# A change to a kernel

A Trainium2 kernel in Tile for eight cores. Each change is traced through the code before it is run; then its result is given, and at the end why.

## The inputs

From the reference program:

~~~python
D_MODEL = 1024
BATCH = 1
SEQ = 512
DEPTH = 1
DEC_BATCH = 1
DEC_SEQ = 512
PAST_LEN = 128
MIX_W = D_MODEL
POOL_W = MIX_W // 2
POOL_WINDOWS = (2, 4, 8, 16)
N_POOL_GROUPS = len(POOL_WINDOWS)
POOL_GC = POOL_W // N_POOL_GROUPS
N_HEADS = 8
QK_NOPE = 64
QK_ROPE = 32
QK_DIM = QK_NOPE + QK_ROPE
V_DIM = 64
ATT_W = N_HEADS * V_DIM
Q_LORA = 384
KV_LORA = 256
ROPE_BASE = 10000.0
Q_BLOCK = 128
ATTN_SCALE = 1.0 / math.sqrt(QK_DIM)
IN_W = POOL_W + Q_LORA + KV_LORA + QK_ROPE
D_FF = int(math.ceil(D_MODEL * 8 / 3 / 256) * 256)
PLE_DIM = 256
EPS = 1e-6
kernel_name = "hybrid_pool_mla_encoder"
_drawn_inputs = setup_float32
def setup_float32(seed: int = 0) -> dict:
    key = jax.random.key(0)
    ks = jax.random.split(key, 24)
    f = jnp.float32
    def nrm(k, shape, fan_in):
        return jax.random.normal(k, shape, f) * (fan_in ** -0.5)
    def gain(k, shape):
        return 1.0 + 0.1 * jax.random.normal(k, shape, f)
    L = DEPTH
    return {
        "x_prompt": jax.random.normal(ks[0], (BATCH, SEQ, D_MODEL), f),
        "x_sample": jax.random.normal(ks[1], (DEC_BATCH, DEC_SEQ, D_MODEL), f),
        "p_prompt": jax.random.normal(ks[2], (DEPTH, BATCH, SEQ, PLE_DIM), f),
        "p_sample": jax.random.normal(ks[3], (DEPTH, DEC_BATCH, DEC_SEQ, PLE_DIM), f),
        "ln1": gain(ks[4], (L, D_MODEL)),
        "w_in": nrm(ks[5], (L, D_MODEL, IN_W), D_MODEL),
        "w_pool": nrm(ks[6], (L, N_POOL_GROUPS, POOL_GC, POOL_GC), POOL_GC),
        "pool_scale": gain(ks[7], (L, POOL_W)),
        "q_a_norm": gain(ks[8], (L, Q_LORA)),
        "w_qb": nrm(ks[9], (L, Q_LORA, N_HEADS * QK_DIM), Q_LORA),
        "kv_a_norm": gain(ks[10], (L, KV_LORA)),
        "w_kvb": nrm(ks[11], (L, KV_LORA, N_HEADS * (QK_NOPE + V_DIM)), KV_LORA),
        "q_norm": gain(ks[12], (L, QK_DIM)),
        "k_norm": gain(ks[13], (L, QK_DIM)),
        "w_o": nrm(ks[14], (L, MIX_W, D_MODEL), MIX_W),
        "ln2": gain(ks[15], (L, D_MODEL)),
        "w_gate": nrm(ks[16], (L, D_MODEL, D_FF), D_MODEL),
        "w_up": nrm(ks[17], (L, D_MODEL, D_FF), D_MODEL),
        "w_down": nrm(ks[18], (L, D_FF, D_MODEL), D_FF),
        "ple_norm": gain(ks[19], (L, D_MODEL)),
        "w_ple_gate": nrm(ks[20], (L, D_MODEL, D_MODEL), D_MODEL),
        "w_ple_proj": nrm(ks[21], (L, PLE_DIM, D_MODEL), PLE_DIM),
    }
def setup_float32(seed=0):
    import zlib
    import numpy as np
    out = dict(_drawn_inputs(seed))
    spreads = {}
    factors = {'q_a_norm': 8.0,
     'kv_a_norm': 6.068,
     'q_norm': 8.0,
     'k_norm': 8.0,
     'ple_norm': 19.616,
     'pool_scale': 3.946,
     'ln2': 2.917}
    for name, (base, spread) in spreads.items():
        noise = np.random.default_rng([zlib.crc32(name.encode()), seed]).standard_normal(out[name].shape)
        drawn = base * np.exp(spread * noise) if base else spread * noise
        out[name] = __import__('jax').numpy.asarray(drawn.astype(out[name].dtype))
    for name, factor in factors.items():
        out[name] = (out[name] * factor).astype(out[name].dtype)
    return out
def setup_inputs():
    return {k: jnp.asarray(v).astype(jnp.bfloat16) for k, v in setup_float32(0).items()}
~~~

## The kernel

This version passes the check below. Parts that the changes do not touch are left out, as marked.

~~~python
import math
import numpy as np
import concourse.bass as bass
import concourse.tile as tile
from concourse import mybir
from concourse.libnrt import (
    PhysicalAddress,
    get_dma_mask_from_physical,
    logical_to_physical_core_id,
)
BF = mybir.dt.bfloat16
HF = mybir.dt.float16
F32 = mybir.dt.float32
AF = mybir.ActivationFunctionType
OP = mybir.AluOpType
AX = mybir.AxisListType
ET = mybir.EngineType
D = 1024
FH = 1408
NF = FH // 128
EPS = 1e-6
SCALE = 1.0 / math.sqrt(96.0)
SEQ = 512
WINDOWS = (2, 4, 8, 16)
# ... lines 25 to 59 left out
def _peer(arm, rank):
    lg = arm.logical - arm.logical % 8 + rank
    ph = logical_to_physical_core_id(lg, arm.node_id_4, trn_type="TRN2")
    pa = PhysicalAddress.from_phys(ph)
    return pa, get_dma_mask_from_physical(arm.pa.phys, ph)
def kernel(tc: tile.TileContext, ins: dict, outs: list) -> None:
# ... lines 66 to 73 left out
    with (
        tc.sbuf_pool(name="sb", bufs=1) as sb,
        tc.tile_pool(name="wk", bufs=2) as wk,
        tc.tile_pool(name="psa", bufs=1, space=bass.MemoryType.PSUM) as psa,
        tc.tile_pool(name="psb", bufs=7, space=bass.MemoryType.PSUM) as psb,
        tc.manual_schedule(),
    ):
        T = lambda shape, dt, name: sb.tile(shape, dt, name=name)
        def sm(name, shape=(128, 512), dt=F32):
            return psb.tile(list(shape), dt, name=name, tag="sm")
        ident = T([128, 128], BF, "ident")
# ... lines 85 to 91 left out
        w_in = sb.tile([128, 8, 1184], BF, name="w_in", tag="w_in")
# ... lines 93 to 95 left out
        w_o = sb.tile([128, 8, D], BF, name="w_o", tag="w_o")
        w_g = T([128, 8, FH], BF, "w_g")
        w_u = T([128, 8, FH], BF, "w_u")
        w_pp = T([128, 2, D], BF, "w_pp")
        gqr = T([128, 2, 32], BF, "gqr")
        kT = T([97, 8, 128], HF, "kT")
        kT_o = T([97, 3, 8, 128], HF, "kT_o")
        va = T([128, 8, 65], BF, "va")
        va_o = T([128, 3, 8, 65], BF, "va_o")
        u = T([128, 512], BF, "u")
        edge = T([128, 512], BF, "edge")
        u2T = T([128, 8, 128], BF, "u2T")
        u2T_o = T([128, 8, 128], BF, "u2T_o")
        R = T([128, 128], F32, "R")
        R_o = T([128, 128], F32, "R_o")
        part = T([128, D], BF, "part")
        part_o = T([128, D], BF, "part_o")
        res = T([128, D], BF, "res")
        g_all = T([128, 8, D], BF, "g_all")
# ... lines 115 to 123 left out
        G = T([96, 1], F32, "G")
        nc.vector.memset(G[:], 1.0)
        nc.vector.memset(kT_o[96:97], 1.0)
        scratch = psa.tile([128, 512], F32, name="scratch")
        def warm(n, cols=512):
            for _ in range(n):
                nc.tensor.matmul(scratch[:, :cols], lhsT=zero[:, 0:128], rhs=zero[:, :cols], start=True, stop=True)
        with tc.collective(
            replica_groups=[list(range(8))],
            shared_outs=[kT_o[0:96], va_o[:], edge[0:32], u2T_o[:], R_o[:], part_o[:], g_all[:]],
            sems=14,
        ) as cc:
            SYNC = mybir.DependencyInfo(mybir.DependencyClass.Sync, mybir.DependencyReason.DATA)
            stream = []
            def load(dst, src, depth=4):
                i = nc.sync.dma_start(out=dst, in_=src)
                if len(stream) >= depth:
                    tc.add_manual_dep(i.ins, stream[-depth].name, SYNC, reason="weight stream")
                stream.append(i.ins)
# ... lines 143 to 181 left out
            for i in range(2):
                load(w_pp[:, i : i + 1], w_pp_v[:, i : i + 1], 3)
            for i in range(8):
                load(w_o[:, i : i + 1], w_o_v[:, i : i + 1], 3)
            w_g_v = ins["w_gate"][0].rearrange("(c p) n -> p c n", p=128)
            w_u_v = ins["w_up"][0].rearrange("(c p) n -> p c n", p=128)
            for a in range(0, FH, 256):
                b = min(a + 256, FH)
                for wt, wv in ((w_g, w_g_v), (w_u, w_u_v)):
                    for h in range(0, 8, 4):
                        load(wt[:, h : h + 4, a:b], wv[:, h : h + 4, a:b], 3)
            w_d = sb.tile([128, NF, D], BF, name="w_d", tag="w_in")
            w_d_v = ins["w_down"][0].rearrange("(c p) n -> p c n", p=128)
            for f in range(NF):
                load(w_d[:, f : f + 1], w_d_v[:, f : f + 1])
            w_pg = sb.tile([128, 8, D], BF, name="w_pg", tag="w_o")
            w_pg_v = ins["w_ple_gate"][0].rearrange("(c p) n -> p c n", p=128)
            for i in range(8):
                load(w_pg[:, i : i + 1], w_pg_v[:, i : i + 1])
            nc.scalar.preload_act_table_set("natural_log_exp_and_others")
            ones = T([128, 128], F32, "ones")
            nc.gpsimd.memset(ones[:], 1.0)
# ... lines 204 to 208 left out
            nc.vector.tensor_copy(out=ident_h[:], in_=ident[:])
            ident_f = T([128, 128], F32, "ident_f")
            nc.gpsimd.tensor_copy(out=ident_f[:], in_=ident[:])
            def rstd(ss, n, name):
                l = T([128, 1], F32, name + "_l")
                o = T([128, 1], F32, name)
                m = T([128, 1], F32, name + "_m")
                nc.scalar.activation(out=l[:], in_=ss, func=AF.Ln, scale=1.0 / n, bias=eps[:])
                nc.scalar.activation(out=o[:], in_=l[:], func=AF.Exp, scale=-0.5)
                nc.gpsimd.tensor_scalar(out=m[:], in0=l[:], scalar1=-0.5, scalar2=None, op0=OP.mult)
                return o, m
            def sumsq(src, n, name, scale=1.0):
                junk = wk.tile([128, n], BF, name=name + "_j", tag="junk")
                ss = T([128, 1], F32, name + "_ss")
                nc.scalar.activation(out=junk[:], in_=src, func=AF.Square, scale=scale, accum_out=ss[:])
                return ss
# ... lines 225 to 229 left out
            def gains_a():
                nc.tensor.transpose(gps[:, :8], ga[:8, :], ident[:8, :8])
                nc.vector.tensor_copy(out=gT[0][:, :8], in_=gps[:, :8])
            xT = T([128, 8, 128], HF, "xT")
            def evac_gain(dst, ps, nm, a, b):
                g = gcols(nm, a, b).unsqueeze(2).broadcast_to([128, b - a, 128])
                nc.vector.tensor_tensor(out=dst[:, a:b, :], in0=ps, in1=g, op=OP.mult)
# ... lines 237 to 244 left out
            evac_gain(xT, xps[0][:], "ln1", 0, 4)
            evac_gain(xT, xps[1][:, 0:2], "ln1", 4, 6)
            ssx = sumsq(x[:], D, "x")
            r1, _ = rstd(ssx[:], D, "r1")
            for c in (6, 7):
                nc.scalar.activation(out=xT[:, c, :], in_=xps[2][:, c - 6, :], func=AF.Copy, scale=gcol("ln1", c))
            def win(ps, cols, cs):
                a, b = cols
                for c in cs:
                    nc.tensor.matmul(ps[:, : b - a], lhsT=xT[:, c, :], rhs=w_in[:, c, a:b], start=c == 0, stop=c == 7)
            def scaled(ps, n, name):
                cn = T([128, n], HF, name + "_n")
                nc.vector.tensor_scalar(out=cn[:], in0=ps[:, :n], scalar1=r1[:], scalar2=None, op0=OP.mult)
                return cn
            def latent_T(cn, n, name, gain):
                k = n // 128
                tp = sm(f"{name}_t", (128, 4, 128), HF)
                for c in range(k):
                    nc.tensor.transpose(tp[:, c, :], cn[:, c * 128 : (c + 1) * 128], ident_h[:])
                cT = T([128, k, 128], HF, name + "_T")
                evac_gain(cT, tp[:, :k], gain, 0, k)
                return cT
            warm(3, 256)
            KV, Q, PL = (896, 1184), (512, 896), (0, 512)
# ... lines 269 to 290 left out
                    )
            kvh = [kvp[j][:].rearrange("p (h d) -> p h d", d=128) for j in range(2)]
            win(zq, Q, (4, 5, 6, 7))
            tabs = []
            for i in range(2):
                tb = T([128, 2, 32], F32, f"tab{i}")
                nc.gpsimd.tensor_tensor(
                    out=tb[:], in0=rope_t[:], in1=gqr[:, i, :].unsqueeze(1).broadcast_to([128, 2, 32]), op=OP.mult
                )
                tabs.append(tb)
            tabq, tabk = tabs
            ktmp = T([128, 2, 32], F32, "ktmp")
            nc.gpsimd.tensor_tensor(out=ktmp[:], in0=kr[:].unsqueeze(1).broadcast_to([128, 2, 32]), in1=tabk[:], op=OP.mult)
            krope = T([128, 2, 16], F32, "krope")
            nc.gpsimd.tensor_tensor(out=krope[:], in0=ktmp[:, :, 0:16], in1=ktmp[:, :, 16:32], op=OP.add)
            kbias = T([128, 1], F32, "kbias")
            nc.gpsimd.tensor_scalar(out=kbias[:], in0=sskr[:], scalar1=EPS, scalar2=None, op0=OP.add)
            def headsq(srcs, d, name, scale):
                out = []
                sqs = []
                for j, src in enumerate(srcs):
                    sq = wk.tile([128, 4, 96], BF, name=f"{name}_sq{j}", tag="hsq")
# ... lines 313 to 335 left out
            def k_half(j):
                hs = slice(4 * j, 4 * j + 4)
                rks, rko = rk[j]
                nc.gpsimd.tensor_tensor(
                    out=k_sb[:, hs, 64:96], in0=krf, in1=rko[:].unsqueeze(2).broadcast_to([128, 4, 32]), op=OP.mult
                )
                nc.vector.tensor_tensor(
                    out=k_sb[:, hs, 0:64], in0=kvh[j][:, :, 0:64], in1=rks[:].unsqueeze(2).broadcast_to([128, 4, 64]), op=OP.mult
                )
            def heads_T(j, src, name):
                ps = sm(f"{name}{j}", (96, 4, 128), HF)
                for h in range(4):
                    nc.tensor.transpose(ps[:, h, :], src[:, 4 * j + h, :], ident_h[:])
                return ps
            k_half(0)
            cqT = latent_T(cqn, 384, "cq", "q_a_norm")
            k_half(1)
            ssq_ = sumsq(zq[:, :384], 384, "cq", scale=r1[:])
            rsq, mq = rstd(ssq_[:], 384, "rsq")
            for j in range(2):
                nc.scalar.activation(out=va[:, 4 * j : 4 * j + 4, 0:64], in_=kvh[j][:, :, 64:128], func=AF.Copy, scale=rskv[:])
            kt0 = heads_T(0, k_sb, "kTp")
            nc.vector.tensor_copy(out=kT[0:96, 0:4, :], in_=kt0[:])
            gps3 = sm("gpsc", (128, 32), BF)
            nc.tensor.transpose(gps3[:, :at], gb[:at, :], ident[:at, :at])
            qp = [sm(f"qp{j}") for j in range(2)]
            def queries(j):
                for c in range(3):
                    nc.tensor.matmul(
                        qp[j][:, 0:384], lhsT=cqT[:, c, :], rhs=w_qb[:, c, 384 * j : 384 * j + 384], start=c == 0, stop=c == 2
                    )
            queries(0)
            kt1 = heads_T(1, k_sb, "kTp")
            nc.vector.tensor_copy(out=kT[0:96, 4:8, :], in_=kt1[:])
            queries(1)
            zp = sm("zp")
            win(zp, PL, range(6))
            s_k, s_v, s_e, s_u, s_r, s_p, *s_out = cc.sems
            def send(arm, items, sem):
                tr = []
                for to, lim, pieces in items:
                    pa, mask = _peer(arm, to)
                    mask &= lim
                    for d, s in pieces:
                        tr.append(
                            bass.RemoteDMATransfer(
                                dma_engine_mask=mask,
                                srcs=[s],
                                dsts=[bass.Dst(d, rid=pa.rid, pnc=pa.pnc, write_sem=sem.sem)],
                            )
                        )
                cc.remote_dma_fused(tr)
            def share(arm, r, dst, src, sem):
                n = 96 if src is kT else 128
                send(arm, [(r ^ j, m, [(dst[0:n, j - 1], src[0:n])]) for j, m in ((2, 0x5555), (3, 0xAAAA))], sem)
                send(arm, [(r ^ 1, 0xFFFF, [(dst[0:n, 0], src[0:n])])], sem)
            for arm in tc.SwitchCoreId([ET.Pool]):
                r = arm.logical % 8
                share(arm, r, kT_o, kT, s_k)
                share(arm, r, va_o, va, s_v)
            cc.wait_inc(s_k, 32, acquire=[kT_o[0:96]])
            cc.wait_inc(s_v, 32, acquire=[va_o[:]])
            qh = [qp[j][:, 0:384].rearrange("p (h d) -> p h d", d=96) for j in range(2)]
            nq = rows["q_norm"][1]
# ... lines 400 to 407 left out
            for j in range(2):
                sq = wk.tile([128, 4, 96], BF, name=f"q_sq{j}", tag="hsq")
# ... lines 410 to 414 left out
            def rotate(j):
                qtmp = wk.tile([128, 4, 2, 32], F32, name=f"qtmp{j}", tag="qtmp")
# ... lines 417 to 453 left out
            for arm in tc.SwitchCoreId([ET.Pool]):
# ... lines 455 to 460 left out
                send(arm, items, s_e)
            cc.wait_inc(s_e, 16, acquire=[edge[0:32]])
            proj = T([128, 2, 512], HF, "proj")
            def ple_proj(j):
                for c in range(2):
                    nc.tensor.matmul(
                        scratch[:], lhsT=pT[:, c, :], rhs=w_pp[:, c, 512 * j : 512 * j + 512], start=c == 0, stop=c == 1
                    )
                nc.scalar.activation(out=proj[:, j, :], in_=scratch[:], func=AF.Copy, scale=0.5)
            yT = T([128, 8, 128], BF, "yT")
            ya = T([128, 8, 64], BF, "ya")
            yaf = ya[:].rearrange("p h d -> p (h d)")
            opt = {}
            pts = {}
            def scores(h):
                sp = sm(f"sp{h}")
                nc.tensor.matmul(sp[:, 0:128], lhsT=qT[0:96, h, :], rhs=kT[0:96, h, :], start=True, stop=True)
                nc.tensor.matmul(sp[:, 128:512], lhsT=qT[0:96, h, :], rhs=kT_o[0:96, :, h, :], start=True, stop=True)
                nc.vector.tensor_reduce(out=nmz[h % 3][:, 96:97], in_=sp[:], axis=AX.X, op=OP.max, negate=True)
            def negmax(h):
                rp = scratch[0:97, 128 * (h % 2) : 128 * (h % 2) + 128]
                nc.tensor.matmul(rp, lhsT=nmz[h % 3][:], rhs=ident[:], start=True, stop=True)
                nc.scalar.activation(out=qT[96:97, h, :], in_=scratch[96:97, 128 * (h % 2) : 128 * (h % 2) + 128], func=AF.Copy)
            def probs(h):
                st = sm(f"st{h}", (128, 4, 128))
                for s in range(4):
                    kk = kT[:, h, :] if s == 0 else kT_o[:, s - 1, h, :]
                    nc.tensor.matmul(st[:, s, :], lhsT=kk, rhs=qT[:, h, :], start=True, stop=True)
                pt = wk.tile([128, 4, 128], BF, name=f"pt{h}", tag="pt")
                nc.scalar.activation(out=pt[:], in_=st[:], func=AF.Exp, scale=SCALE)
                pts[h] = pt
            def values(h):
                hh, i = divmod(h, 4)
                if i == 0:
                    opt[hh] = sm(f"op{hh}", (128, 4, 65))
                for s in range(4):
                    vv = va[:, h, :] if s == 0 else va_o[:, s - 1, h, :]
                    nc.tensor.matmul(opt[hh][:, i, :], lhsT=pts[h][:, s, :], rhs=vv, start=s == 0, stop=s == 3)
            def normalise(hh):
                rc = wk.tile([128, 4, 1], F32, name=f"rc{hh}", tag="rc")
                nc.vector.reciprocal(out=rc[:], in_=opt[hh][:, :, 64:65])
                nc.vector.tensor_tensor(
                    out=ya[:, 4 * hh : 4 * hh + 4, :],
                    in0=opt[hh][:, :, 0:64],
                    in1=rc[:].broadcast_to([128, 4, 64]),
                    op=OP.mult,
                )
            def heads_out(hh):
                yap = sm(f"yap{hh}", (128, 2, 128), BF)
                for c in range(2):
                    cc_ = 2 * hh + c
                    nc.tensor.transpose(yap[:, c, :], yaf[:, 128 * cc_ : 128 * cc_ + 128], ident[:])
                nc.vector.tensor_copy(out=yT[:, 4 + 2 * hh : 6 + 2 * hh, :], in_=yap[:])
            def pool_mean():
                mp = sm("mp", (128, 4, 128))
                for g in range(4):
                    gs = slice(128 * g, 128 * g + 128)
                    nc.tensor.matmul(mp[:, g, :], lhsT=u[:, gs], rhs=band[:, g, :], start=True, stop=False)
                    nc.tensor.matmul(mp[:, g, :], lhsT=edge[:, gs], rhs=halo[:, g, :], start=False, stop=True)
                mT = T([128, 4, 128], BF, "mT")
                nc.vector.tensor_copy(out=mT[:], in_=mp[:])
                return mT
            def pool_out(mT):
                yp = sm("yp", (128, 4, 128))
                for g in range(4):
                    nc.tensor.matmul(yp[:, g, :], lhsT=w_pool[:, g, :], rhs=mT[:, g, :], start=True, stop=True)
                nc.vector.tensor_tensor(
                    out=yT[:, 0:4, :],
                    in0=yp[:],
                    in1=gcols("pool_scale", 0, 4).unsqueeze(2).broadcast_to([128, 4, 128]),
                    op=OP.mult,
                )
            def out_proj(cs, j):
                js_ = slice(512 * j, 512 * j + 512)
                for c in cs:
                    nc.tensor.matmul(hp1[j][:], lhsT=yT[:, c, :], rhs=w_o[:, c, js_], start=False, stop=c == 7)
            for h in range(10):
                if h < 8:
                    scores(h)
                if 2 <= h:
                    negmax(h - 2)
                if 3 <= h:
                    probs(h - 3)
                if 4 <= h:
                    values(h - 4)
                if h == 7:
                    mT = pool_mean()
                    normalise(0)
                if h == 9:
                    pool_out(mT)
            probs(7)
            values(6)
            heads_out(0)
            out_proj(range(4), 0)
            values(7)
            normalise(1)
            nc.scalar.preload_act_table_set("silu_and_others")
            hp1[1] = sm("hp11")
            nc.tensor.matmul(hp1[1][:], lhsT=ident[:], rhs=x[:, 512:1024], start=True, stop=False)
            out_proj(range(4), 1)
            pT = T([128, 2, 128], BF, "pT")
            ptp = sm("ptp", (128, 2, 128), BF)
            for c in range(2):
                nc.tensor.transpose(ptp[:, c, :], p[:, 128 * c : 128 * c + 128], ident[:])
            nc.scalar.activation(out=pT[:], in_=ptp[:], func=AF.Copy)
            heads_out(1)
            out_proj((4, 5), 0)
            out_proj((4, 5), 1)
            out_proj((6, 7), 0)
            out_proj((6, 7), 1)
            h1 = T([128, D], HF, "h1")
            ss2 = T([128, 2], F32, "ss2")
            def square(src, j, ss, scale):
                junk = wk.tile([128, 512], BF, name=f"{ss.name}_j{j}", tag="junk2")
                nc.scalar.activation(
                    out=junk[:], in_=src[:, 512 * j : 512 * j + 512], func=AF.Square, scale=scale, accum_out=ss[:, j : j + 1]
                )
            def rsqrt(ss, e, name):
                a = T([128, 1], F32, name + "_a")
                o = T([128, 1], F32, name)
                b = T([128, 1], F32, name + "_b")
                nc.gpsimd.tensor_scalar(out=a[:], in0=ss[:, 0:1], scalar1=e, scalar2=None, op0=OP.add)
                nc.gpsimd.tensor_tensor(out=b[:], in0=ss[:, 1:2], in1=a[:], op=OP.add)
                nc.gpsimd.tensor_tensor(out=o[:], in0=b[:], in1=mhalf[:], op=OP.pow)
                return o
            def transposed(src, dst, gain, a, name):
                ps = sm(f"{name}{a}", (128, 2, 128), HF)
                for c in range(2):
                    nc.tensor.transpose(ps[:, c, :], src[:, 128 * (a + c) : 128 * (a + c) + 128], ident_h[:])
                if a % 4:
                    for c in range(2):
                        nc.scalar.activation(out=dst[:, a + c, :], in_=ps[:, c, :], func=AF.Copy, scale=gcol(gain, a + c))
                else:
                    g = gcols(gain, a, a + 2).unsqueeze(2).broadcast_to([128, 2, 128])
                    nc.vector.tensor_tensor(out=dst[:, a : a + 2, :], in0=ps[:], in1=g, op=OP.mult)
            def h1_half(j):
                js = 512 * j
                nc.vector.tensor_copy(out=h1[:, js : js + 256], in_=hp1[j][:, 0:256])
                nc.scalar.activation(out=h1[:, js + 256 : js + 512], in_=hp1[j][:, 256:512], func=AF.Copy)
                transposed(h1, u2T, "ln2", 4 * j, "u2t")
                transposed(h1, u2T, "ln2", 4 * j + 2, "u2t")
            h1_half(0)
            ple_proj(0)
            hid = [T([128, NF, 128], BF, f"hid{s}") for s in range(2)]
            sides = ((u2T, R), (u2T_o, R_o))
            def ffn_matmuls(s, pst, w, f, i, cs, one):
                fs = slice(128 * f, 128 * f + 128)
                for c in cs:
                    nc.tensor.matmul(
                        pst[:, i, :],
                        lhsT=w[:, c, fs],
                        rhs=sides[s][0][:, c, :],
                        start=c == 0 and (i == 0 or one),
                        stop=c == 7 and (i == 3 or one),
                    )
            def ffn_act(s, a, b, gp, up):
                n = b - a
                gr = wk.tile([128, 4, 128], F32, name=f"gr{s}{a}", tag="gr")
# ... lines 619 to 621 left out
                sl = wk.tile([128, 4, 128], BF, name=f"sl{s}{a}", tag="sl")
# ... lines 623 to 631 left out
                ffn_act(s, a, b, gp, up)
            gp = sm("gp00", (128, 4, 128))
            up = sm("up00", (128, 4, 128))
            for f in range(4):
                ffn_matmuls(0, gp, w_g, f, f, range(4), False)
                ffn_matmuls(0, up, w_u, f, f, range(4), False)
                if f == 0:
                    h1_half(1)
                if f == 1:
                    ple_proj(1)
            for j in range(2):
                square(h1, j, ss2, D**-0.5)
            rr = rsqrt(ss2, EPS, "rr")
            diag = T([128, 128], F32, "diag")
            nc.vector.tensor_scalar(out=diag[:], in0=ident_f[:], scalar1=rr[:], scalar2=None, op0=OP.mult)
            for arm in tc.SwitchCoreId([ET.Pool]):
                send(arm, [(arm.logical % 8 ^ 1, 0xFFFF, [(u2T_o[:], u2T[:])])], s_u)
            for f in range(4):
                ffn_matmuls(0, gp, w_g, f, f, range(4, 8), False)
                ffn_matmuls(0, up, w_u, f, f, range(4, 8), False)
            nc.tensor.matmul(scratch[:, 0:128], lhsT=ones[:], rhs=diag[:], start=True, stop=True)
            nc.scalar.activation(out=R[:], in_=scratch[:, 0:128], func=AF.Copy)
            for arm in tc.SwitchCoreId([ET.Pool]):
                send(arm, [(arm.logical % 8 ^ 1, 0xFFFF, [(R_o[:], R[:])])], s_r)
            cc.wait_inc(s_u, 16, acquire=[u2T_o[:]])
            cc.wait_inc(s_r, 16, acquire=[R_o[:]])
            ffn_act(0, 0, 4, gp, up)
            ffn_group(1, 0)
# ... lines 660 to 663 left out
            def down(hd, dst, j, fs=range(NF)):
                for f in fs:
                    nc.tensor.matmul(
                        dst, lhsT=hd[:, f, :], rhs=w_d[:, f, 512 * j : 512 * j + 512], start=f == 0, stop=f == NF - 1
                    )
# ... lines 669 to 672 left out
            for arm in tc.SwitchCoreId([ET.Pool]):
                r = arm.logical % 8
                send(arm, [(r ^ 1, 0xFFFF, [(part_o[:], part[:])])], s_p)
            cc.wait_inc(s_p, 16, acquire=[part_o[:]])
            h2 = T([128, D], HF, "h2")
            hb = T([128, D], F32, "hb")
            base = T([128, D], HF, "base")
            ssp = T([128, 2], F32, "ssp")
            nT = T([128, 8, 128], BF, "nT")
            dp0 = [sm(f"dp0{j}") for j in range(2)]
            down(hid[0], dp0[0][:], 0)
            for j in range(2):
                js = slice(512 * j, 512 * j + 512)
                nc.vector.scalar_tensor_tensor(
                    out=hb[:, js], in0=part_o[:, js], scalar=rr[:], in1=h1[:, js], op0=OP.mult, op1=OP.add
                )
            def residual(j):
                js = slice(512 * j, 512 * j + 512)
                nc.vector.scalar_tensor_tensor(
                    out=h2[:, js], in0=dp0[j][:], scalar=rr[:], in1=hb[:, js], op0=OP.mult, op1=OP.add
                )
            residual(0)
            down(hid[0], dp0[1][:], 1, range(5))
            for a in (0, 2):
                transposed(h2, nT, "ple_norm", a, "plt")
            square(h2, 0, ssp, 2.0 * D**-0.5)
            down(hid[0], dp0[1][:], 1, range(5, NF))
            residual(1)
            nc.gpsimd.tensor_tensor(out=base[:, 0:512], in0=h2[:, 0:512], in1=proj[:, 0, :], op=OP.add)
            square(h2, 1, ssp, 2.0 * D**-0.5)
            pg = [sm(f"plg{q}", (128, 256)) for q in range(4)]
            def gate(q, cs):
                for c in cs:
                    nc.tensor.matmul(
                        pg[q][:], lhsT=nT[:, c, :], rhs=w_pg[:, c, 256 * q : 256 * q + 256], start=c == 0, stop=c == 7
                    )
            gate(0, range(2))
            for a in (4, 6):
                transposed(h2, nT, "ple_norm", a, "plt")
            rp_half = rsqrt(ssp, 4.0 * EPS, "rph")
            nc.gpsimd.tensor_tensor(out=base[:, 512:1024], in0=h2[:, 512:1024], in1=proj[:, 1, :], op=OP.add)
            gate(0, range(2, 4))
            gate(1, range(4))
            projf = proj[:].rearrange("p a b -> p (a b)")
            for q in range(4):
                gate(q, range(4, 8) if q < 2 else range(8))
                qs = slice(256 * q, 256 * q + 256)
                th = wk.tile([128, 256], HF, name=f"th{q}", tag="th")
                nc.scalar.activation(out=th[:], in_=pg[q][:], func=AF.Tanh, scale=rp_half[:])
                nc.vector.tensor_tensor(out=th[:], in0=th[:], in1=projf[:, qs], op=OP.mult)
                nc.vector.tensor_tensor(out=res[:, qs], in0=th[:], in1=base[:, qs], op=OP.add)
            for arm in tc.SwitchCoreId([ET.Pool, ET.SP]):
                r = arm.logical % 8
                for q in range(4):
# ... lines 727 to 731 left out
                        continue
                    o0, o1 = (outs[i][0].rearrange("(r p) d -> p r d", p=128) for i in range(2))
                    nc.sync.dma_start(out=o0[:, 0, qs], in_=res[:, qs])
                    cc.wait_inc(far, 4 * 8, acquire=[g_all[:, 4:8, qs]])
                    nc.sync.dma_start(out=o1[:, :, qs], in_=g_all[:, 4:8, qs])
                    cc.wait_inc(near, 3 * 16, acquire=[g_all[:, 1:4, qs]])
                    nc.sync.dma_start(out=o0[:, 1:4, qs], in_=g_all[:, 1:4, qs])
~~~

## The check

Each version is built for the chip and then run in the instruction-level simulator with its race detector on. The run must end, and the outputs must be finite and agree with the reference within bounds. A version can fail by a data race, a semaphore race, a deadlock, NaN or inf, wrong values, a read of memory that it has not written, or a refusal by the build. The simulator fills memory that was never written with NaN and refuses most reads of bytes that still belong to an earlier tile. Tile gives a tile its slot at its first write; tiles of one tag take their slots in the order in which the code first writes them, while other ready work may be reordered; a deadlock over slots is found when the kernel is built.

## Change 1, to the kernel above

~~~diff
--- before.py
+++ after.py
@@ -131,7 +131,7 @@
         with tc.collective(
             replica_groups=[list(range(8))],
             shared_outs=[kT_o[0:96], va_o[:], edge[0:32], u2T_o[:], R_o[:], part_o[:], g_all[:]],
-            sems=14,
+            sems=16,
         ) as cc:
             SYNC = mybir.DependencyInfo(mybir.DependencyClass.Sync, mybir.DependencyReason.DATA)
             stream = []
@@ -182,22 +182,16 @@
             for i in range(2):
                 load(w_pp[:, i : i + 1], w_pp_v[:, i : i + 1], 3)
             for i in range(8):
-                load(w_o[:, i : i + 1], w_o_v[:, i : i + 1], 3)
+                load(w_o[:, i : i + 1], w_o_v[:, i : i + 1], 3 if i < 4 else 4)
             w_g_v = ins["w_gate"][0].rearrange("(c p) n -> p c n", p=128)
             w_u_v = ins["w_up"][0].rearrange("(c p) n -> p c n", p=128)
-            for a in range(0, FH, 256):
+            def load_ffn(a):
                 b = min(a + 256, FH)
                 for wt, wv in ((w_g, w_g_v), (w_u, w_u_v)):
                     for h in range(0, 8, 4):
-                        load(wt[:, h : h + 4, a:b], wv[:, h : h + 4, a:b], 3)
-            w_d = sb.tile([128, NF, D], BF, name="w_d", tag="w_in")
-            w_d_v = ins["w_down"][0].rearrange("(c p) n -> p c n", p=128)
-            for f in range(NF):
-                load(w_d[:, f : f + 1], w_d_v[:, f : f + 1])
-            w_pg = sb.tile([128, 8, D], BF, name="w_pg", tag="w_o")
-            w_pg_v = ins["w_ple_gate"][0].rearrange("(c p) n -> p c n", p=128)
-            for i in range(8):
-                load(w_pg[:, i : i + 1], w_pg_v[:, i : i + 1])
+                        load(wt[:, h : h + 4, a:b], wv[:, h : h + 4, a:b])
+            load_ffn(0)
+            load_ffn(256)
             nc.scalar.preload_act_table_set("natural_log_exp_and_others")
             ones = T([128, 128], F32, "ones")
             nc.gpsimd.memset(ones[:], 1.0)
@@ -209,13 +203,14 @@
             nc.vector.tensor_copy(out=ident_h[:], in_=ident[:])
             ident_f = T([128, 128], F32, "ident_f")
             nc.gpsimd.tensor_copy(out=ident_f[:], in_=ident[:])
-            def rstd(ss, n, name):
+            def rstd(ss, n, name, scaled=True):
                 l = T([128, 1], F32, name + "_l")
                 o = T([128, 1], F32, name)
-                m = T([128, 1], F32, name + "_m")
+                m = T([128, 1], F32, name + "_m") if scaled else None
                 nc.scalar.activation(out=l[:], in_=ss, func=AF.Ln, scale=1.0 / n, bias=eps[:])
                 nc.scalar.activation(out=o[:], in_=l[:], func=AF.Exp, scale=-0.5)
-                nc.gpsimd.tensor_scalar(out=m[:], in0=l[:], scalar1=-0.5, scalar2=None, op0=OP.mult)
+                if scaled:
+                    nc.gpsimd.tensor_scalar(out=m[:], in0=l[:], scalar1=-0.5, scalar2=None, op0=OP.mult)
                 return o, m
             def sumsq(src, n, name, scale=1.0):
                 junk = wk.tile([128, n], BF, name=name + "_j", tag="junk")
@@ -245,7 +240,7 @@
             evac_gain(xT, xps[0][:], "ln1", 0, 4)
             evac_gain(xT, xps[1][:, 0:2], "ln1", 4, 6)
             ssx = sumsq(x[:], D, "x")
-            r1, _ = rstd(ssx[:], D, "r1")
+            r1 = rstd(ssx[:], D, "r1", False)[0]
             for c in (6, 7):
                 nc.scalar.activation(out=xT[:, c, :], in_=xps[2][:, c - 6, :], func=AF.Copy, scale=gcol("ln1", c))
             def win(ps, cols, cs):
@@ -291,20 +286,18 @@
                     )
             kvh = [kvp[j][:].rearrange("p (h d) -> p h d", d=128) for j in range(2)]
             win(zq, Q, (4, 5, 6, 7))
-            tabs = []
-            for i in range(2):
-                tb = T([128, 2, 32], F32, f"tab{i}")
+            kbias = T([128, 1], F32, "kbias")
+            nc.gpsimd.tensor_scalar(out=kbias[:], in0=sskr[:], scalar1=EPS, scalar2=None, op0=OP.add)
+            tabq, tabk = (T([128, 2, 32], F32, f"tab{i}") for i in range(2))
+            def table(tb, i):
                 nc.gpsimd.tensor_tensor(
                     out=tb[:], in0=rope_t[:], in1=gqr[:, i, :].unsqueeze(1).broadcast_to([128, 2, 32]), op=OP.mult
                 )
-                tabs.append(tb)
-            tabq, tabk = tabs
+            table(tabk, 1)
             ktmp = T([128, 2, 32], F32, "ktmp")
             nc.gpsimd.tensor_tensor(out=ktmp[:], in0=kr[:].unsqueeze(1).broadcast_to([128, 2, 32]), in1=tabk[:], op=OP.mult)
             krope = T([128, 2, 16], F32, "krope")
             nc.gpsimd.tensor_tensor(out=krope[:], in0=ktmp[:, :, 0:16], in1=ktmp[:, :, 16:32], op=OP.add)
-            kbias = T([128, 1], F32, "kbias")
-            nc.gpsimd.tensor_scalar(out=kbias[:], in0=sskr[:], scalar1=EPS, scalar2=None, op0=OP.add)
             def headsq(srcs, d, name, scale):
                 out = []
                 sqs = []
@@ -350,10 +343,12 @@
             k_half(0)
             cqT = latent_T(cqn, 384, "cq", "q_a_norm")
             k_half(1)
+            table(tabq, 0)
             ssq_ = sumsq(zq[:, :384], 384, "cq", scale=r1[:])
             rsq, mq = rstd(ssq_[:], 384, "rsq")
             for j in range(2):
                 nc.scalar.activation(out=va[:, 4 * j : 4 * j + 4, 0:64], in_=kvh[j][:, :, 64:128], func=AF.Copy, scale=rskv[:])
+            warm(1, 256)
             kt0 = heads_T(0, k_sb, "kTp")
             nc.vector.tensor_copy(out=kT[0:96, 0:4, :], in_=kt0[:])
             gps3 = sm("gpsc", (128, 32), BF)
@@ -364,14 +359,15 @@
                     nc.tensor.matmul(
                         qp[j][:, 0:384], lhsT=cqT[:, c, :], rhs=w_qb[:, c, 384 * j : 384 * j + 384], start=c == 0, stop=c == 2
                     )
+            warm(1, 384)
             queries(0)
             kt1 = heads_T(1, k_sb, "kTp")
             nc.vector.tensor_copy(out=kT[0:96, 4:8, :], in_=kt1[:])
             queries(1)
             zp = sm("zp")
             win(zp, PL, range(6))
-            s_k, s_v, s_e, s_u, s_r, s_p, *s_out = cc.sems
-            def send(arm, items, sem):
+            s_k, s_v, s_e, s_u, s_r, s_p, l_k, l_v, *s_out = cc.sems
+            def send(arm, items, sem, done=None):
                 tr = []
                 for to, lim, pieces in items:
                     pa, mask = _peer(arm, to)
@@ -384,15 +380,17 @@
                                 dsts=[bass.Dst(d, rid=pa.rid, pnc=pa.pnc, write_sem=sem.sem)],
                             )
                         )
-                cc.remote_dma_fused(tr)
-            def share(arm, r, dst, src, sem):
+                cc.remote_dma_fused(tr, local_sem=done)
+            def share(arm, r, dst, src, sem, done):
                 n = 96 if src is kT else 128
-                send(arm, [(r ^ j, m, [(dst[0:n, j - 1], src[0:n])]) for j, m in ((2, 0x5555), (3, 0xAAAA))], sem)
-                send(arm, [(r ^ 1, 0xFFFF, [(dst[0:n, 0], src[0:n])])], sem)
+                send(arm, [(r ^ j, m, [(dst[0:n, j - 1], src[0:n])]) for j, m in ((2, 0x5555), (3, 0xAAAA))], sem, done)
+                send(arm, [(r ^ 1, 0xFFFF, [(dst[0:n, 0], src[0:n])])], sem, done)
             for arm in tc.SwitchCoreId([ET.Pool]):
                 r = arm.logical % 8
-                share(arm, r, kT_o, kT, s_k)
-                share(arm, r, va_o, va, s_v)
+                share(arm, r, kT_o, kT, s_k, l_k)
+                share(arm, r, va_o, va, s_v, l_v)
+                cc.wait_inc(l_k, 32, acquire_for_writing=[kT[0:96]])
+                cc.wait_inc(l_v, 32, acquire_for_writing=[va[:]])
             cc.wait_inc(s_k, 32, acquire=[kT_o[0:96]])
             cc.wait_inc(s_v, 32, acquire=[va_o[:]])
             qh = [qp[j][:, 0:384].rearrange("p (h d) -> p h d", d=96) for j in range(2)]
@@ -462,11 +460,12 @@
             cc.wait_inc(s_e, 16, acquire=[edge[0:32]])
             proj = T([128, 2, 512], HF, "proj")
             def ple_proj(j):
+                prp = sm(f"prp{j}")
                 for c in range(2):
                     nc.tensor.matmul(
-                        scratch[:], lhsT=pT[:, c, :], rhs=w_pp[:, c, 512 * j : 512 * j + 512], start=c == 0, stop=c == 1
+                        prp[:], lhsT=pT[:, c, :], rhs=w_pp[:, c, 512 * j : 512 * j + 512], start=c == 0, stop=c == 1
                     )
-                nc.scalar.activation(out=proj[:, j, :], in_=scratch[:], func=AF.Copy, scale=0.5)
+                nc.scalar.activation(out=proj[:, j, :], in_=prp[:], func=AF.Copy, scale=0.5)
             yT = T([128, 8, 128], BF, "yT")
             ya = T([128, 8, 64], BF, "ya")
             yaf = ya[:].rearrange("p h d -> p (h d)")
@@ -478,9 +477,9 @@
                 nc.tensor.matmul(sp[:, 128:512], lhsT=qT[0:96, h, :], rhs=kT_o[0:96, :, h, :], start=True, stop=True)
                 nc.vector.tensor_reduce(out=nmz[h % 3][:, 96:97], in_=sp[:], axis=AX.X, op=OP.max, negate=True)
             def negmax(h):
-                rp = scratch[0:97, 128 * (h % 2) : 128 * (h % 2) + 128]
+                rp = (scratch if h % 2 else sm(f"nr{h}"))[0:97, 0:128]
                 nc.tensor.matmul(rp, lhsT=nmz[h % 3][:], rhs=ident[:], start=True, stop=True)
-                nc.scalar.activation(out=qT[96:97, h, :], in_=scratch[96:97, 128 * (h % 2) : 128 * (h % 2) + 128], func=AF.Copy)
+                nc.scalar.activation(out=qT[96:97, h, :], in_=rp[96:97, :], func=AF.Copy)
             def probs(h):
                 st = sm(f"st{h}", (128, 4, 128))
                 for s in range(4):
@@ -518,12 +517,15 @@
                     nc.tensor.matmul(mp[:, g, :], lhsT=u[:, gs], rhs=band[:, g, :], start=True, stop=False)
                     nc.tensor.matmul(mp[:, g, :], lhsT=edge[:, gs], rhs=halo[:, g, :], start=False, stop=True)
                 mT = T([128, 4, 128], BF, "mT")
+                return mp, mT
+            def pool_proj(mean):
+                mp, mT = mean
                 nc.vector.tensor_copy(out=mT[:], in_=mp[:])
-                return mT
-            def pool_out(mT):
                 yp = sm("yp", (128, 4, 128))
                 for g in range(4):
                     nc.tensor.matmul(yp[:, g, :], lhsT=w_pool[:, g, :], rhs=mT[:, g, :], start=True, stop=True)
+                return yp
+            def pool_out(yp):
                 nc.vector.tensor_tensor(
                     out=yT[:, 0:4, :],
                     in0=yp[:],
@@ -534,37 +536,46 @@
                 js_ = slice(512 * j, 512 * j + 512)
                 for c in cs:
                     nc.tensor.matmul(hp1[j][:], lhsT=yT[:, c, :], rhs=w_o[:, c, js_], start=False, stop=c == 7)
-            for h in range(10):
-                if h < 8:
-                    scores(h)
+            pT = T([128, 2, 128], BF, "pT")
+            for h in range(8):
+                scores(h)
+                if h == 1:
+                    ptp = sm("ptp", (128, 2, 128), BF)
+                    for c in range(2):
+                        nc.tensor.transpose(ptp[:, c, :], p[:, 128 * c : 128 * c + 128], ident[:])
+                    nc.scalar.activation(out=pT[:], in_=ptp[:], func=AF.Copy)
+                    warm(2, 256)
                 if 2 <= h:
                     negmax(h - 2)
                 if 3 <= h:
                     probs(h - 3)
                 if 4 <= h:
                     values(h - 4)
-                if h == 7:
+                if h == 6:
                     mT = pool_mean()
-                    normalise(0)
-                if h == 9:
-                    pool_out(mT)
+            normalise(0)
+            negmax(6)
+            probs(5)
+            values(4)
+            negmax(7)
+            yp = pool_proj(mT)
+            probs(6)
+            values(5)
+            pool_out(yp)
             probs(7)
+            heads_out(0)
+            ple_proj(0)
             values(6)
-            heads_out(0)
+            hp1[1] = sm("hp11")
+            nc.tensor.matmul(hp1[1][:], lhsT=ident[:], rhs=x[:, 512:1024], start=True, stop=False)
             out_proj(range(4), 0)
             values(7)
             normalise(1)
             nc.scalar.preload_act_table_set("silu_and_others")
-            hp1[1] = sm("hp11")
-            nc.tensor.matmul(hp1[1][:], lhsT=ident[:], rhs=x[:, 512:1024], start=True, stop=False)
             out_proj(range(4), 1)
-            pT = T([128, 2, 128], BF, "pT")
-            ptp = sm("ptp", (128, 2, 128), BF)
-            for c in range(2):
-                nc.tensor.transpose(ptp[:, c, :], p[:, 128 * c : 128 * c + 128], ident[:])
-            nc.scalar.activation(out=pT[:], in_=ptp[:], func=AF.Copy)
+            out_proj((4, 5), 0)
             heads_out(1)
-            out_proj((4, 5), 0)
+            ple_proj(1)
             out_proj((4, 5), 1)
             out_proj((6, 7), 0)
             out_proj((6, 7), 1)
@@ -583,24 +594,36 @@
                 nc.gpsimd.tensor_tensor(out=b[:], in0=ss[:, 1:2], in1=a[:], op=OP.add)
                 nc.gpsimd.tensor_tensor(out=o[:], in0=b[:], in1=mhalf[:], op=OP.pow)
                 return o
-            def transposed(src, dst, gain, a, name):
+            def transposed(src, dst, gain, a, name, eng, n=2):
                 ps = sm(f"{name}{a}", (128, 2, 128), HF)
-                for c in range(2):
+                for c in range(n):
                     nc.tensor.transpose(ps[:, c, :], src[:, 128 * (a + c) : 128 * (a + c) + 128], ident_h[:])
-                if a % 4:
-                    for c in range(2):
+                if eng is nc.scalar:
+                    for c in range(n):
                         nc.scalar.activation(out=dst[:, a + c, :], in_=ps[:, c, :], func=AF.Copy, scale=gcol(gain, a + c))
                 else:
-                    g = gcols(gain, a, a + 2).unsqueeze(2).broadcast_to([128, 2, 128])
-                    nc.vector.tensor_tensor(out=dst[:, a : a + 2, :], in0=ps[:], in1=g, op=OP.mult)
-            def h1_half(j):
-                js = 512 * j
-                nc.vector.tensor_copy(out=h1[:, js : js + 256], in_=hp1[j][:, 0:256])
-                nc.scalar.activation(out=h1[:, js + 256 : js + 512], in_=hp1[j][:, 256:512], func=AF.Copy)
-                transposed(h1, u2T, "ln2", 4 * j, "u2t")
-                transposed(h1, u2T, "ln2", 4 * j + 2, "u2t")
-            h1_half(0)
-            ple_proj(0)
+                    g = gcols(gain, a, a + n).unsqueeze(2).broadcast_to([128, n, 128])
+                    nc.vector.tensor_tensor(out=dst[:, a : a + n, :], in0=ps[:, :n], in1=g, op=OP.mult)
+            for i in range(2):
+                nc.vector.tensor_copy(out=h1[:, 256 * i : 256 * i + 256], in_=hp1[0][:, 256 * i : 256 * i + 256])
+            for i in range(2):
+                nc.scalar.activation(
+                    out=h1[:, 512 + 256 * i : 768 + 256 * i], in_=hp1[1][:, 256 * i : 256 * i + 256], func=AF.Copy
+                )
+            for a, eng in ((0, nc.vector), (2, nc.vector), (4, nc.scalar), (6, nc.scalar)):
+                transposed(h1, u2T, "ln2", a, "u2t", eng)
+            for arm in tc.SwitchCoreId([ET.Pool]):
+                send(arm, [(arm.logical % 8 ^ 1, 0xFFFF, [(u2T_o[:], u2T[:])])], s_u)
+            for a in range(512, FH, 256):
+                load_ffn(a)
+            w_d = sb.tile([128, NF, D], BF, name="w_d", tag="w_in")
+            w_d_v = ins["w_down"][0].rearrange("(c p) n -> p c n", p=128)
+            for f in range(NF):
+                load(w_d[:, f : f + 1], w_d_v[:, f : f + 1])
+            w_pg = sb.tile([128, 8, D], BF, name="w_pg", tag="w_o")
+            w_pg_v = ins["w_ple_gate"][0].rearrange("(c p) n -> p c n", p=128)
+            for i in range(8):
+                load(w_pg[:, i : i + 1], w_pg_v[:, i : i + 1])
             hid = [T([128, NF, 128], BF, f"hid{s}") for s in range(2)]
             sides = ((u2T, R), (u2T_o, R_o))
             def ffn_matmuls(s, pst, w, f, i, cs, one):
@@ -632,23 +655,15 @@
                 ffn_act(s, a, b, gp, up)
             gp = sm("gp00", (128, 4, 128))
             up = sm("up00", (128, 4, 128))
-            for f in range(4):
-                ffn_matmuls(0, gp, w_g, f, f, range(4), False)
-                ffn_matmuls(0, up, w_u, f, f, range(4), False)
-                if f == 0:
-                    h1_half(1)
-                if f == 1:
-                    ple_proj(1)
+            for cs in ((0, 1), (2, 3), (4, 5), (6, 7)):
+                for f in range(4):
+                    ffn_matmuls(0, gp, w_g, f, f, cs, False)
+                    ffn_matmuls(0, up, w_u, f, f, cs, False)
             for j in range(2):
                 square(h1, j, ss2, D**-0.5)
             rr = rsqrt(ss2, EPS, "rr")
             diag = T([128, 128], F32, "diag")
             nc.vector.tensor_scalar(out=diag[:], in0=ident_f[:], scalar1=rr[:], scalar2=None, op0=OP.mult)
-            for arm in tc.SwitchCoreId([ET.Pool]):
-                send(arm, [(arm.logical % 8 ^ 1, 0xFFFF, [(u2T_o[:], u2T[:])])], s_u)
-            for f in range(4):
-                ffn_matmuls(0, gp, w_g, f, f, range(4, 8), False)
-                ffn_matmuls(0, up, w_u, f, f, range(4, 8), False)
             nc.tensor.matmul(scratch[:, 0:128], lhsT=ones[:], rhs=diag[:], start=True, stop=True)
             nc.scalar.activation(out=R[:], in_=scratch[:, 0:128], func=AF.Copy)
             for arm in tc.SwitchCoreId([ET.Pool]):
@@ -677,45 +692,68 @@
             h2 = T([128, D], HF, "h2")
             hb = T([128, D], F32, "hb")
             base = T([128, D], HF, "base")
-            ssp = T([128, 2], F32, "ssp")
+            ssp = T([128, 3], F32, "ssp")
             nT = T([128, 8, 128], BF, "nT")
-            dp0 = [sm(f"dp0{j}") for j in range(2)]
-            down(hid[0], dp0[0][:], 0)
-            for j in range(2):
-                js = slice(512 * j, 512 * j + 512)
+            dp0 = [sm(f"dp0{i}") for i in range(3)]
+            parts = ((0, 512), (512, 768), (768, 1024))
+            def down0(i, fs):
+                a, b = parts[i]
+                for f in fs:
+                    nc.tensor.matmul(
+                        dp0[i][:, : b - a], lhsT=hid[0][:, f, :], rhs=w_d[:, f, a:b], start=f == 0, stop=f == NF - 1
+                    )
+            def residual(i):
+                a, b = parts[i]
                 nc.vector.scalar_tensor_tensor(
-                    out=hb[:, js], in0=part_o[:, js], scalar=rr[:], in1=h1[:, js], op0=OP.mult, op1=OP.add
-                )
-            def residual(j):
-                js = slice(512 * j, 512 * j + 512)
+                    out=h2[:, a:b], in0=dp0[i][:, : b - a], scalar=rr[:], in1=hb[:, a:b], op0=OP.mult, op1=OP.add
+                )
+                junk = wk.tile([128, 512], BF, name=f"ssp_j{i}", tag="junk2")
+                nc.scalar.activation(
+                    out=junk[:, : b - a], in_=h2[:, a:b], func=AF.Square, scale=2.0 * D**-0.5, accum_out=ssp[:, i : i + 1]
+                )
+            def half(i):
+                a, b = parts[i]
+                nc.gpsimd.tensor_tensor(out=base[:, a:b], in0=h2[:, a:b], in1=projf[:, a:b], op=OP.add)
+            projf = proj[:].rearrange("p a b -> p (a b)")
+            down0(0, range(NF))
+            for a in (0, 512):
                 nc.vector.scalar_tensor_tensor(
-                    out=h2[:, js], in0=dp0[j][:], scalar=rr[:], in1=hb[:, js], op0=OP.mult, op1=OP.add
+                    out=hb[:, a : a + 512], in0=part_o[:, a : a + 512], scalar=rr[:], in1=h1[:, a : a + 512], op0=OP.mult, op1=OP.add
                 )
             residual(0)
-            down(hid[0], dp0[1][:], 1, range(5))
-            for a in (0, 2):
-                transposed(h2, nT, "ple_norm", a, "plt")
-            square(h2, 0, ssp, 2.0 * D**-0.5)
-            down(hid[0], dp0[1][:], 1, range(5, NF))
+            down0(1, range(NF))
+            transposed(h2, nT, "ple_norm", 0, "plt", nc.vector)
+            transposed(h2, nT, "ple_norm", 2, "plt", nc.scalar)
+            part_sum = [T([128, 1], F32, f"ssp_s{i}") for i in range(2)]
+            nc.gpsimd.tensor_scalar(out=part_sum[0][:], in0=ssp[:, 0:1], scalar1=4.0 * EPS, scalar2=None, op0=OP.add)
+            half(0)
             residual(1)
-            nc.gpsimd.tensor_tensor(out=base[:, 0:512], in0=h2[:, 0:512], in1=proj[:, 0, :], op=OP.add)
-            square(h2, 1, ssp, 2.0 * D**-0.5)
+            down0(2, range(8))
+            nc.gpsimd.tensor_tensor(out=part_sum[1][:], in0=ssp[:, 1:2], in1=part_sum[0][:], op=OP.add)
+            half(1)
+            transposed(h2, nT, "ple_norm", 4, "plt", nc.scalar)
+            down0(2, range(8, NF))
+            residual(2)
             pg = [sm(f"plg{q}", (128, 256)) for q in range(4)]
             def gate(q, cs):
                 for c in cs:
                     nc.tensor.matmul(
                         pg[q][:], lhsT=nT[:, c, :], rhs=w_pg[:, c, 256 * q : 256 * q + 256], start=c == 0, stop=c == 7
                     )
-            gate(0, range(2))
-            for a in (4, 6):
-                transposed(h2, nT, "ple_norm", a, "plt")
-            rp_half = rsqrt(ssp, 4.0 * EPS, "rph")
-            nc.gpsimd.tensor_tensor(out=base[:, 512:1024], in0=h2[:, 512:1024], in1=proj[:, 1, :], op=OP.add)
-            gate(0, range(2, 4))
-            gate(1, range(4))
-            projf = proj[:].rearrange("p a b -> p (a b)")
+            gate(0, range(4))
+            transposed(h2, nT, "ple_norm", 6, "plt", nc.vector, 1)
+            transposed(h2, nT, "ple_norm", 7, "plt", nc.scalar, 1)
+            rp_half = T([128, 1], F32, "rph")
+            part_sum.append(T([128, 1], F32, "ssp_s2"))
+            nc.gpsimd.tensor_tensor(out=part_sum[2][:], in0=ssp[:, 2:3], in1=part_sum[1][:], op=OP.add)
+            nc.gpsimd.tensor_tensor(out=rp_half[:], in0=part_sum[2][:], in1=mhalf[:], op=OP.pow)
+            half(2)
+            gate(0, (4, 5))
+            gate(1, range(2))
+            gate(0, (6, 7))
             for q in range(4):
-                gate(q, range(4, 8) if q < 2 else range(8))
+                if q:
+                    gate(q, range(2 if q == 1 else 0, 8))
                 qs = slice(256 * q, 256 * q + 256)
                 th = wk.tile([128, 256], HF, name=f"th{q}", tag="th")
                 nc.scalar.activation(out=th[:], in_=pg[q][:], func=AF.Tanh, scale=rp_half[:])
@@ -732,7 +770,7 @@
                         continue
                     o0, o1 = (outs[i][0].rearrange("(r p) d -> p r d", p=128) for i in range(2))
                     nc.sync.dma_start(out=o0[:, 0, qs], in_=res[:, qs])
+                    cc.wait_inc(near, 3 * 16, acquire=[g_all[:, 1:4, qs]])
+                    nc.sync.dma_start(out=o0[:, 1:4, qs], in_=g_all[:, 1:4, qs])
                     cc.wait_inc(far, 4 * 8, acquire=[g_all[:, 4:8, qs]])
                     nc.sync.dma_start(out=o1[:, :, qs], in_=g_all[:, 4:8, qs])
-                    cc.wait_inc(near, 3 * 16, acquire=[g_all[:, 1:4, qs]])
-                    nc.sync.dma_start(out=o0[:, 1:4, qs], in_=g_all[:, 1:4, qs])
~~~

### Trace

1. The hunks in order:
   - `sems` goes from 14 to 16.
   - Weight-stream depths change, and the FFN loads become `load_ffn(a)`, with blocks 0 and 256 early.
   - `rstd`'s third tile becomes optional. `kbias`, `tabk` and `tabq` are reordered.
   - Three `warm` calls are added on `scratch`.
   - `send` gains `local_sem`, with `l_k` and `l_v` waited on in the Pool arm.
   - `ple_proj` moves to tag `sm`, and even `negmax` heads also move to `sm`.
   - `pool_mean` is split. The attention tail, `pT` and `out_proj` are reordered.
   - `transposed` gains an engine and a count. h1 evacuation and the u2T send move earlier, and the remaining loads move after them.
   - FFN side 0 goes chunk-outer.
   - The tail uses three `dp0` parts, `ssp` has three columns, and the gates are reordered.
   - The near and far waits are swapped.

2. Semaphores. Unpacking `s_k, s_v, s_e, s_u, s_r, s_p, l_k, l_v, *s_out` takes 8 of 16 and leaves 8 in `s_out`. Before, it was 6 of 14, also 8, so the output names keep their count.

3. Can `l_k` be met by different increments, or never reach 32? `share` issues one fused send with masks 0x5555 and 0xAAAA (8 + 8 engines) and one with 0xFFFF (16), both with `done`. The remote counts of the printed waits follow the mask: `s_k` takes 8 + 8 + 16 = 32. By the same count the local total is 32, and the wait asks for the whole total, so no partial set satisfies it. `l_v` is a separate semaphore with the same sum. The Trainium skill says that only the full count of a DMA's semaphore means completion, which this wait respects.

4. Can the new Pool waits hang? All four sends are issued before `cc.wait_inc(l_k, 32, ...)`. Local completion needs the transfers to finish, not a peer's later instruction. Every core issues its sends before it waits, so no cycle of cores forms. `kT[0:96]` and `va[:]` are the bytes sent. Later readers of them, such as `scores`, are only ordered later.

5. Reordered Pool work. `kbias` reads `sskr`. The old place was two printed operations later, neither of which writes `sskr`, so it is already written. `table(tabk, 1)` precedes `ktmp`, which reads it. `tabq` is written after `k_half(1)`. Its visible definition precedes the query section, while the bodies of `rotate` and `q_half` are partly left out. `r1` takes element 0 of the returned pair, and its third tile was discarded before too.

6. Weights. `load_ffn` runs for 0 and 256, then 512, 768, 1024 and 1280, the last cut to 1408, so all columns are written. The first FFN group reads columns 0 to 511 and follows the first two blocks. `w_d` shares tag `w_in`, and it is now first written after the printed `win` calls. `w_pg` shares `w_o` and now follows the last `out_proj`. Its slot wait therefore points only backwards.

7. Do seven `sm` slots suffice, with the added `nr` and `prp`, the moved `ptp` and long-lived `mp`?
   - At h=4: sp4, nr2, st1, op0, with `hp1[0]` open.
   - At h=6: sp6, nr4, st3, mp, with op0 and `hp1[0]`. That is six even if none of these has yet been drained.
   - At h=7: sp7 and st4 follow readers already issued: the reduce of sp6, the copy of nr4, the Exp of st3.
   - After the loop: nr6, st5, op1, yp, st6, st7, yap0, prp0, hp11. What stays open to a later instruction at most points is `hp1[0]`, mp or yp, op1 and hp11.

   Each new tile waits only for readers earlier in the code, so the in-order queues form no cycle.

8. `wk` tag `pt` has two buffers. probs(4) at h=7 needs pt2, read by values(2) at h=6. After the loop come probs(5) after values(3), probs(6) after values(4), and probs(7) after values(5). Each frees the slot in time. `nmz[h % 3]` is rewritten by scores(h) after negmax(h-3), issued one trip earlier. `qT[96:97]` is written by negmax(6) and negmax(7) before probs(6) and probs(7).

9. `negmax` slicing: the matmul fills 97 rows by 128 columns, and ScalarE reads row 96 of that same view. Odd heads share `scratch[0:97, 0:128]`, so negmax(3) must follow the copy of negmax(1). Tile orders that write after read. The `warm` calls overwrite `scratch` only where no later reader wants the old contents.

10. Attention tail. normalise(0) follows values(3), which is issued at h=7. `pool_out` writes yT 0 to 3 before `out_proj(range(4), 0)`. heads_out(0) writes yT 4 and 5 before `(4, 5)`, and heads_out(1) writes 6 and 7 before `(6, 7)`. `hp1[1]` gets its start=True matmul before its first accumulation. `pT` is filled at h=1, before `ple_proj(0)`. `pool_mean` at h=6 still follows the `s_e` wait for `edge`.

11. Does the chunk-outer FFN lose partial sums? Only c=0, i=0 has start=True. In trip `(0, 1)`, f=0 clears the bank. For f=1, 2 and 3 chunk 0 finds clear bits and overwrites, and chunk 1 adds. Trips `(2, 3)` to `(6, 7)` add without another start. By the Trainium skill's PSUM rule a matmul without the first flag overwrites where the bit is clear, and the four regions are disjoint columns, so the sums hold. u2T chunks 0 to 7 are written by the calls with a = 0, 2, 4, 6. The u2T send follows them, and u2T is not rewritten.

12. Tail. Parts 0:512, 512:768 and 768:1024 cover D. `dp0[2]` splits its accumulation into f 0 to 7 and 8 to 10 with other banks between, so its bits survive. `hb` is written in both halves before residual(0). plt0 and plt2 need part 0, plt4 needs part 1, and plt6 and plt7 need part 2, which holds by order. For n=1 the gain is broadcast to [128, 1, 128] against `ps[:, :1]`, matching shapes with nothing unwritten read.

13. Values: `ssp` columns sum 4h²/D. `part_sum[0]` adds 4·EPS once, the next two add columns 1 and 2, and the power gives half the reciprocal norm as before. gate(0) takes chunks 0-3, 4-5, 6-7, gate(1) takes 0-1 then 2-7, and gates 2 and 3 take all eight. `projf` is bound before the first `half`. GpSimd operands here are all SBUF.

14. The output waits `near` and `far` keep their counts and each precedes the DMA reading its own slice of `g_all`, so the swap changes only the order.

15. No fault was followed to a failure. The riskiest new access is the local-completion wait on `kT` and `va` inside the Pool arm, closed by `cc.wait_inc(l_k, 32, ...)` matching 8 + 8 + 16. The PSUM slot order is next and closes on earlier readers. The forecast is a pass, with some doubt over the left-out lines and the local semaphore.

Verdict before the run: it passes the check (chance of passing: 83 in 100).

### Result

The version passed the check.

## Why change 1 passed

A near version failed with a semaphore race:

~~~text
concourse.bass_interp.WorkerRaceCondition: Worker process crashed during simulation: 3 (exit code 1), 4 (exit code 1), 5 (exit code 1), 6 (exit code 1), 7 (exit code 1), 8 (exit code 1)
Worker 3 raised bass_rust.SemaphoreRace: Pool (I-25514) clears semaphore 107:collective_6_88 from 32 to 0 but is not ordered after these increments of it, which may then land after it:
Pool (I-2971) (incremented it to 16)
Pool (I-2972) (incremented it to 32)
(The other workers' errors are in this exception's `raised`, and on stderr.)
~~~

From that version to this one:

~~~diff
--- before.py
+++ after.py
@@ -390,4 +390,6 @@
                 share(arm, r, kT_o, kT, s_k, l_k)
                 share(arm, r, va_o, va, s_v, l_v)
+                cc.wait_inc(l_k, 32, acquire_for_writing=[kT[0:96]])
+                cc.wait_inc(l_v, 32, acquire_for_writing=[va[:]])
             cc.wait_inc(s_k, 32, acquire=[kT_o[0:96]])
             cc.wait_inc(s_v, 32, acquire=[va_o[:]])
~~~

The place where it could most easily have broken is the new local count. `cc.remote_dma_fused(tr, local_sem=done)` makes each send that `share` issues raise a semaphore on the sending core, `l_k` or `l_v`; the other sends leave `done` at None. What keeps it right is the pair `cc.wait_inc(l_k, 32, acquire_for_writing=[kT[0:96]])` and `cc.wait_inc(l_v, 32, acquire_for_writing=[va[:]])`.

The near version differs only by lacking those two lines. Its message says that Pool clears semaphore 107 "from 32 to 0 but is not ordered after these increments of it", the two that took it to 16 and to 32. Two steps of 16 fit the two fused sends in `share`: 8 + 8 under masks 0x5555 and 0xAAAA, then 16 under 0xFFFF. Semaphore 107 is `l_k` or `l_v`, since the lines that differ announce only those two; the message prints no variable name, so it does not say which.

The deciding rule fits the message. `cc.wait_inc` announces a count, and at the end of a Tile kernel every announced count is waited for. A count never announced is not waited for, so the clear has nothing behind it. With 32 announced, the clear follows both increments. Here the call itself holds no engine; later writes of `kT[0:96]` and `va[:]` wait for the count, and so does the end of the kernel. No run on a chip is shown for either version.

The trace in hindsight. The forecast was right. Step 3 decided it: 8 + 8 + 16 = 32, which the near version's 16 and 32 confirm. The clear of the semaphore, the real risk, was not named.

Step 4, "before it waits" and "new Pool waits": false, as `cc.wait_inc` by default executes nothing and holds no engine. Its "Later readers of them, such as `scores`, are only ordered later" is false: of the later accesses to these buffers, `acquire_for_writing` holds the writes, not the reads. Step 1's "waited on in the Pool arm" and step 15's "local-completion wait" on Pool repeat the first error.

Step 5, "two printed operations later": false; four GpSimd calls stood between (two tables, `ktmp`, `krope`), none writing `sskr`. That step also rested on left-out `rotate` and `q_half`.

The result settles step 15's doubt about the local semaphore, in the simulator, and the build that succeeded bears out step 7 on slots.

To carry over. When a change gives remote sends a `local_sem`, check that each such semaphore's full count is announced by a `cc.wait_inc`, even if no later instruction needs the buffer, because the clear must be ordered after the increments.
